# A change to a kernel

A Trainium2 kernel in Tile. Each change is traced through the code before it is run; then its result is given, and at the end why.

## The inputs

From the reference program:

~~~python
D_MODEL = 2048
BATCH = 1
SEQ = 256
DEPTH = 1
RWKV_WIDTH = D_MODEL // 2
RWKV_HEAD_DIM = 64
RWKV_HEADS = RWKV_WIDTH // RWKV_HEAD_DIM
DECAY_LORA = max(32, int(round(1.8 * RWKV_WIDTH ** 0.5 / 32)) * 32)
AAA_LORA = max(32, int(round(1.8 * RWKV_WIDTH ** 0.5 / 32)) * 32)
GATE_LORA = max(32, int(round(0.6 * RWKV_WIDTH ** 0.8 / 32)) * 32)
RWKV_COLS = 3 * RWKV_WIDTH + DECAY_LORA + AAA_LORA + GATE_LORA
RWKV_SPLITS = (RWKV_WIDTH, 2 * RWKV_WIDTH, 3 * RWKV_WIDTH,
               3 * RWKV_WIDTH + DECAY_LORA, 3 * RWKV_WIDTH + DECAY_LORA + AAA_LORA)
GN_EPS = 64e-5
L2_EPS = 1e-12
POOL_WIDTH = D_MODEL // 2
POOL_WINDOWS = (2, 4, 8, 16)
POOL_GROUPS = len(POOL_WINDOWS)
POOL_GROUP_DIM = POOL_WIDTH // POOL_GROUPS
IN_COLS = RWKV_COLS + POOL_WIDTH + 2 * D_MODEL
IN_SPLITS = (RWKV_COLS, RWKV_COLS + POOL_WIDTH, RWKV_COLS + POOL_WIDTH + D_MODEL)
D_FF = int(math.ceil(8 * D_MODEL / 3 / 256)) * 256
MACARON_WEIGHT = 0.5
NORM_EPS = 1e-6
def setup_inputs(seed: int = 0) -> dict:
    key = jax.random.key(seed)
    ks = iter(jax.random.split(key, 40))
    L, D, W = DEPTH, D_MODEL, RWKV_WIDTH
    def nrm(shape, scale):
        return jax.random.normal(next(ks), shape, jnp.float32) * scale
    def gain(shape):
        return 1.0 + nrm(shape, 0.1)
    return {
        'x': nrm((BATCH, SEQ, D), 1.0),
        'ln_ffn1_pre': gain((L, D)),
        'ln_ffn1_post': gain((L, D)),
        'ffn1_gate': nrm((L, D, D_FF), D ** -0.5),
        'ffn1_up': nrm((L, D, D_FF), D ** -0.5),
        'ffn1_down': nrm((L, D_FF, D), D_FF ** -0.5),
        'ln_mix_pre': gain((L, D)),
        'ln_mix_post': gain((L, D)),
        'w_in': nrm((L, D, IN_COLS), D ** -0.5),
        'rwkv_mu': jax.random.uniform(next(ks), (L, RWKV_COLS), jnp.float32),
        'rwkv_w0': jax.random.uniform(next(ks), (L, W), jnp.float32, -6.0, -0.5),
        'rwkv_w2': nrm((L, DECAY_LORA, W), 0.1),
        'rwkv_a0': nrm((L, W), 0.3),
        'rwkv_a2': nrm((L, AAA_LORA, W), 0.1),
        'rwkv_g2': nrm((L, GATE_LORA, W), GATE_LORA ** -0.5),
        'rwkv_k_k': 0.85 + nrm((L, W), 0.1),
        'rwkv_k_a': gain((L, W)),
        'rwkv_r_k': nrm((L, RWKV_HEADS, RWKV_HEAD_DIM), 0.1),
        'rwkv_gn_w': gain((L, W)),
        'rwkv_gn_b': nrm((L, W), 0.01),
        'w_proj_a': nrm((L, W, D), W ** -0.5),
        'pool_w': nrm((L, POOL_GROUPS, POOL_GROUP_DIM, POOL_GROUP_DIM), POOL_GROUP_DIM ** -0.5),
        'pool_scale': gain((L, POOL_WIDTH)),
        'w_proj_b': nrm((L, POOL_WIDTH, D), POOL_WIDTH ** -0.5),
        'w_out': nrm((L, D, D), D ** -0.5),
        'ln_ffn2_pre': gain((L, D)),
        'ln_ffn2_post': gain((L, D)),
        'ffn2_gate': nrm((L, D, D_FF), D ** -0.5),
        'ffn2_up': nrm((L, D, D_FF), D ** -0.5),
        'ffn2_down': nrm((L, D_FF, D), D_FF ** -0.5),
    }
def setup_inputs(seed=0):
    import zlib
    import numpy as np
    out = dict(_drawn_inputs(seed))
    spreads = {}
    factors = {'rwkv_w2': 3.902, 'rwkv_gn_b': 8.0}
    for name, (base, spread) in spreads.items():
        noise = np.random.default_rng([zlib.crc32(name.encode()), seed]).standard_normal(out[name].shape)
        drawn = base * np.exp(spread * noise) if base else spread * noise
        out[name] = jnp.asarray(drawn.astype(out[name].dtype))
    for name, factor in factors.items():
        out[name] = (out[name] * factor).astype(out[name].dtype)
    return out
~~~

## The kernel

This version passes the check below. Parts that the changes do not touch are left out, as marked.

~~~python
import itertools
import math
from contextlib import ExitStack
import concourse.bass as bass
import concourse.tile as tile
from concourse import mybir
from concourse.masks import make_identity
F32 = mybir.dt.float32
F32R = mybir.dt.float32r
AF = mybir.ActivationFunctionType
ALU = mybir.AluOpType
AX = mybir.AxisListType
PSUM = bass.MemoryType.PSUM
P = 128
D = 2048
S = 256
DFF = 5632
NKD = D // P
NKF = DFF // P
W = 1024
NKW = W // P
HD = 64
C = 64
NCH = S // C
RCOLS = 3360
POOL_WINDOWS = (2, 4, 8, 16)
NORM_EPS = 1e-6
GN_EPS = 64e-5
DECAY_C = math.exp(-0.5)
W32_BUFS = 4
WS_BUFS = 5
BOOST = 2000
MM, MC = 0.2265, 0.12
NUNITS = 33
STAG = 10
TB = 4
ROWS = [("ln_mix_pre", 16), ("ln_ffn2_pre", 16), ("mu", 26), ("w0", 8), ("a0", 8),
        ("k_k", 8), ("k_a", 8)]
ROWS2 = [("r_k", 8), ("gn_w", 8), ("gn_b", 8), ("pool_scale", 8)]
class Block:
    def __init__(s, tc, ctx):
        s.tc = tc
        s.nc = nc = tc.nc
        E = ctx.enter_context
        s.n = 0
        s.cp = E(tc.tile_pool(name="cp", bufs=1))
        s.wp = E(tc.tile_pool(name="wp", bufs=3))
        s.up = E(tc.tile_pool(name="up", bufs=NUNITS))
        s.tp = E(tc.tile_pool(name="tp", bufs=TB))
        s.sp = E(tc.tile_pool(name="sp", bufs=4))
        s.dp = E(tc.tile_pool(name="dp", bufs=1, space=bass.MemoryType.DRAM))
        s.pm = E(tc.tile_pool(name="pm", bufs=4, space=PSUM))
        s.pt = E(tc.tile_pool(name="pt", bufs=4, space=PSUM))
        s.ident = s.const([P, P], "ident")
        make_identity(nc, s.ident)
        s.mhalf = s.const([P, 16], "mhalf")
        nc.gpsimd.memset(s.mhalf, -0.5)
    def nm(s, p):
        s.n += 1
        return f"{p}_{s.n}"
    def const(s, shape, name, dt=F32):
        return s.cp.tile(list(shape), dt, tag=name, name=name)
    def unit(s, shape=(P, 1024), dt=F32, p="u"):
        return s.up.tile(list(shape), dt, tag="u", name=s.nm(p))
    def tmp(s, p="t"):
        return s.tp.tile([P, 512], F32, tag="t", name=s.nm(p))
    def rtmp(s, p="r"):
        return s.tp.tile([P, 256], F32, tag="r", name=s.nm(p), bufs=3)
    def small(s, w, tag, bufs=4):
        return s.sp.tile([P, w], F32, tag=tag, name=s.nm(tag), bufs=bufs)
    def psum(s, p="pt"):
        return s.pt.tile([P, 512], F32, tag="pt", name=s.nm(p))
    def load_w(s, w, k0, nk, c0, cw, split=False):
# ... lines 74 to 76 left out
        for j in range(k0, k0 + nk, step):
            n = min(step, k0 + nk - j)
            w32 = s.wp.tile([P, 1024], F32, tag="w32", name=s.nm("w32"), bufs=W32_BUFS)
            wH = s.wp.tile([P, 1024], F32R, tag="wH", name=s.nm("wH"), bufs=WS_BUFS)
            wL = s.wp.tile([P, 1024], F32R, tag="wL", name=s.nm("wL"), bufs=WS_BUFS)
# ... lines 82 to 91 left out
    def split_w(s, fill):
        w32 = s.wp.tile([P, 1024], F32, tag="w32", name=s.nm("w32"), bufs=W32_BUFS)
        wH = s.wp.tile([P, 1024], F32R, tag="wH", name=s.nm("wH"), bufs=WS_BUFS)
        wL = s.wp.tile([P, 1024], F32R, tag="wL", name=s.nm("wL"), bufs=WS_BUFS)
        fill(w32.rearrange("p (a b) -> p a b", a=2))
        s.nc.scalar.copy(wH, w32)
        s.nc.vector.tensor_tensor(out=wL, in0=w32, in1=wH.bitcast(F32), op=ALU.subtract)
        return [t.rearrange("p (a b) -> p a b", a=2) for t in (wH, wL)]
    def mm3(s, ps, aH, aL, bH, bL, start, stop):
        nc = s.nc
        nc.tensor.matmul(ps, aH, bH, start=start, stop=False)
        nc.tensor.matmul(ps, aH, bL, start=False, stop=False)
        nc.tensor.matmul(ps, aL, bH, start=False, stop=stop)
    def gemm_tok(s, w, c0, at, KT, evac, lead=False, trail=False, first=False):
        pss = [s.pm.tile([P, 512], F32, tag="mm", name=s.nm("mm")) for _ in range(2)]
        def do(k, wH, wL, h):
            xH, xL = at(k)
            s.mm3(pss[h], xH[:, h * P:h * P + P], xL[:, h * P:h * P + P], wH, wL,
                  k == 0, k == KT - 1)
# ... lines 111 to 138 left out
    def tok_g(s, w, c0, at, KT, evac):
        pss = [s.pm.tile([P, 512], F32, tag="mm", name=s.nm("mm")) for _ in range(2)]
        for k0 in range(0, KT, 4):
            for k, wH, wL in s.load_w(w, k0, min(4, KT - k0), c0, 512):
                xH, xL = at(k)
                for h in range(2):
                    s.mm3(pss[h], xH[:, h * P:h * P + P], xL[:, h * P:h * P + P], wH, wL,
                          k == 0, k == KT - 1)
                    yield 3 * MM
        with s.tc.high_priority(offset=BOOST):
            for h in range(2):
                evac(h, pss[h])
    def pair_g(s, w, cols, at, KT, kh, evacs):
        pss = [[s.pm.tile([P, 512], F32, tag="mm", name=s.nm("mm")) for _ in range(2)]
               for _ in cols]
        for k0, k1 in ((0, kh), (kh, KT)):
            for i, c0 in enumerate(cols):
                for k, wH, wL in s.load_w(w, k0, k1 - k0, c0, 512):
                    xH, xL = at(k)
                    for h in range(2):
                        s.mm3(pss[i][h], xH[:, h * P:h * P + P], xL[:, h * P:h * P + P],
                              wH, wL, k == 0, k == KT - 1)
                        yield 3 * MM
            yield None
        for i in range(len(cols)):
            for h in range(2):
                evacs[i](h, pss[i][h])
    def ch_g(s, w, c0, cw, at, KT, evac, kstep):
        blocks = [(b, min(P, cw - b)) for b in range(0, cw, P)]
        banks = [s.pm.tile([P, 512], F32, tag="mm", name=s.nm("mc"))
                 for _ in range(0, len(blocks), 2)]
        for k0 in range(0, KT, kstep):
            for k, wH, wL in s.load_w(w, k0, min(kstep, KT - k0), c0, cw):
                xH, xL = at(k)
                for i, (b, m) in enumerate(blocks):
                    o = banks[i // 2][:m, i % 2 * S:i % 2 * S + S]
                    h_, l_ = wH[:, b:b + m], wL[:, b:b + m]
                    one = k == 0 and i % 2 == 0
                    for n, (lh, rh) in enumerate(((h_, xH), (l_, xH), (h_, xL))):
                        s.nc.tensor.matmul(o, lh, rh, start=one and n == 0,
                                           stop=k == KT - 1 and n == 2,
                                           skip_group_check=True)
                    yield 3 * MC
        with s.tc.high_priority(offset=BOOST):
            evac([bk.rearrange("p (i t) -> p i t", i=2) for bk in banks])
    def rstd(s, ss, n):
        nc = s.nc
        t = s.small(1, "rt", bufs=2)
        nc.vector.tensor_reduce(out=t, in_=ss, axis=AX.X, op=ALU.add)
        t2 = s.small(1, "rt2", bufs=2)
        nc.vector.tensor_scalar(out=t2, in0=t, scalar1=1.0 / n, scalar2=NORM_EPS,
                                op0=ALU.mult, op1=ALU.add)
        r = s.small(1, "rs", bufs=8)
        nc.gpsimd.tensor_tensor(out=r, in0=t2, in1=s.mhalf[:, :1], op=ALU.pow)
        return r
    def new_T(s, nu):
        return [(s.unit((P, 4, S), F32R, "xH"), s.unit((P, 4, S), F32R, "xL"))
                for _ in range(nu)]
    @staticmethod
    def T_at(T):
        return lambda k: (T[k // 4][0][:, k % 4], T[k // 4][1][:, k % 4])
    def transpose_split(s, src, T, j, h, gT=None):
        nc = s.nc
        ps = s.psum("tr").rearrange("p (k t) -> p k t", k=4)
# ... lines 203 to 216 left out
    def turn(s, T1, h, src):
        s.nc.vector.transpose(out=T1[:, h * 512:h * 512 + 512], in_=src)
    def shuffle_split(s, T1, T, j):
        nc = s.nc
        x32 = s.unit((P, 4, S), F32, "x32")
        src = T1.rearrange("p (h k j c) -> p h k j c", h=2, k=4, j=4)
        dst = x32.rearrange("p k (h i c) -> p h k i c", h=2, i=4)
        for i in range(4):
            for q in range(4):
                nc.scalar.copy(dst[q * 32:q * 32 + 32, :, :, i],
                               src[i * 32:i * 32 + 32, :, :, q])
        dH, dL = T[j]
        nc.scalar.copy(dH, x32)
        nc.vector.tensor_tensor(out=dL, in0=x32, in1=dH.bitcast(F32), op=ALU.subtract)
    def sumsq(s, src, acc):
        s.nc.scalar.activation(out=s.rtmp("junk").bitcast(mybir.dt.bfloat16), in_=src, func=AF.Square, accum_out=acc)
    def ffn(s, wg, wu, wd, uT, rs, gpost, resid, emit, reload, first=False):
        nc = s.nc
        hT = s.new_T(NKF // 4)
        at = s.T_at(uT)
# ... lines 237 to 239 left out
            def ev_g(h, ps):
                sg = s.tmp("sg")
                nc.scalar.activation(out=sg, in_=ps, func=AF.Sigmoid, scale=rs[h])
                nc.vector.scalar_tensor_tensor(out=sg, in0=ps, scalar=rs[h], in1=sg,
                                               op0=ALU.mult, op1=ALU.mult)
                sig[h] = sg
            def ev_u(h, ps):
                nc.vector.scalar_tensor_tensor(out=sig[h], in0=ps, scalar=rs[h], in1=sig[h],
                                               op0=ALU.mult, op1=ALU.mult)
                s.turn(T1, h, sig[h])
                if h == 1:
                    s.shuffle_split(T1, hT, b)
            s.gemm_tok(wg, b * 512, at, NKD, ev_g, lead=(b == 0), first=first and b == 0)
            s.gemm_tok(wu, b * 512, at, NKD, ev_u)
        s.post(wd, s.T_at(hT), NKF, gpost, 0.5, resid, emit, reload)
    def post(s, wd, at, KT, gpost, fac, resid, emit, reload):
        nc = s.nc
        gb = [s.unit(p="gb") for _ in range(2)]
        fg = [[s.unit(p="fg") for _ in range(2)] for _ in range(2)]
        ss = [s.small(4, "ss") for _ in range(2)]
        def cc_(u, c):
            return u[c // 2][:, (c % 2) * 512:(c % 2) * 512 + 512]
# ... lines 262 to 264 left out
        for c in range(4):
            def ev(h, ps):
# ... lines 267 to 283 left out
                nc.vector.tensor_scalar(out=r2, in0=ss[h][:, 3:4], scalar1=kf,
                                        scalar2=part[h], op0=ALU.mult, op1=ALU.add)
                r = s.small(1, "rs", bufs=8)
                nc.gpsimd.tensor_tensor(out=r, in0=r2, in1=s.mhalf[:, :1], op=ALU.pow)
                rr[h] = r
                for hh, q in ([(0, 0), (0, 1)] if h == 0 else
                              [(1, 0), (1, 1), (0, 2), (0, 3), (1, 2), (1, 3)]):
                    o = cc_(fg[hh], q)
# ... lines 292 to 294 left out
                    emit(hh, q, o)
            s.gemm_tok(wd, c * 512, at, KT, ev, trail=(c == 3))
    def next_pre(s, gT):
        uT = s.new_T(4)
        ss = [s.small(4, "ss2") for _ in range(2)]
        rs = [None, None]
        def emit(h, c, ap):
            s.transpose_split(ap, uT, c, h, gT)
            s.sumsq(ap, ss[h][:, c:c + 1])
            if c == 3:
                rs[h] = s.rstd(ss[h], D)
        return uT, rs, emit
    def setup_mixer(s, prm):
        nc = s.nc
        s.col = {}
        def load_rows(rows, name):
            n = sum(r for _, r in rows)
# ... lines 312 to 315 left out
            for nme, r in rows:
                offs.append((nme, o, r))
                if nme == "mu":
                    nc.sync.dma_start(out=t[o:o + 26, :P],
                                      in_=prm["mu"][:26 * P].rearrange("(k p) -> k p", p=P))
                    nc.sync.dma_start(out=t[o + 26:o + 27, :RCOLS - 26 * P],
                                      in_=prm["mu"][26 * P:].unsqueeze(0))
                    o += 27
                    continue
                nc.sync.dma_start(out=t[o:o + r, :P],
                                  in_=prm[nme].rearrange("(k p) -> k p", p=P))
                o += r
            ps = s.psum("pr")
            nc.tensor.transpose(ps[:, :P], t[:, :P], s.ident)
            ct = s.const([P, o], name)
            nc.vector.tensor_copy(ct, ps[:, :o])
            for nme, o, r in offs:
                s.col[nme] = ct[:, o:o + (27 if nme == "mu" else r)]
        load_rows(ROWS, "cols1")
        load_rows(ROWS2, "cols2")
        omu = s.const([P, 27], "omu")
        nc.vector.tensor_scalar(out=omu, in0=s.col["mu"], scalar1=-1.0, scalar2=1.0,
                                op0=ALU.mult, op1=ALU.add)
        s.col["omu"] = omu
        oka = s.const([P, 8], "oka")
        nc.vector.tensor_scalar(out=oka, in0=s.col["k_a"], scalar1=-1.0, scalar2=1.0,
                                op0=ALU.mult, op1=ALU.add)
        s.col["oka"] = oka
        m = s.mask = s.const([P, 2, C], "mask")
        nc.gpsimd.memset(m, 1.0)
# ... lines 346 to 351 left out
        nc.vector.tensor_reduce(out=s.dup, in_=s.ident.rearrange("p (b d g) -> p d b g", b=4, d=2),
                                axis=AX.XY, op=ALU.add)
        s.bones = s.const([P, P], "bones")
        nc.gpsimd.memset(s.bones, 0.0)
        for h in range(2):
            nc.gpsimd.memset(s.bones[h * 64:h * 64 + 64, h * 64:h * 64 + 64], 1.0)
        s.zb = s.const([P, 2, S + 16], "zb")
        nc.gpsimd.memset(s.zb[:, :, :16], 0.0)
# ... lines 360 to 362 left out
    def shift(s, ps, m, mc, outs):
        nc = s.nc
        n = len(outs)
        z = s.tmp("z").rearrange("p (i t) -> p i t", i=2)[:m, :n]
        nc.vector.tensor_tensor(out=z, in0=ps, in1=s.rsb[:m].unsqueeze(1)
                                .to_broadcast([m, n, S]), op=ALU.mult)
        for i, out in enumerate(outs):
            zm = s.zb[:m, i, 15:]
            nc.scalar.activation(out=zm[:, 1:], in_=z[:, i], func=AF.Copy,
                                 scale=s.col["mu"][:m, mc + i:mc + i + 1])
            nc.vector.scalar_tensor_tensor(out=out, in0=z[:, i],
                                           scalar=s.col["omu"][:m, mc + i:mc + i + 1],
                                           in1=zm[:, :S], op0=ALU.mult, op1=ALU.add)
    def mixer(s, prm, uT, rs, resid, emit, gpost, reload):
        nc = s.nc
        w_in = prm["w_in"]
        at = s.T_at(uT)
        s.rsb = s.const([P, S], "rsb")
        sgb0 = s.unit((P, 2, 512), F32, "sgb0")
        def ev_sig(dst):
            def ev(h, ps):
                nc.scalar.activation(out=dst(h), in_=ps, func=AF.Sigmoid, scale=rs[h])
            return ev
        GA, GB = RCOLS + W, RCOLS + W + D
        s.gemm_tok(w_in, GB, at, NKD, ev_sig(lambda h: sgb0[:, h]), lead=True)
        for h in range(2):
            t = s.tmp("rb")
            nc.vector.tensor_copy(t[:, :P], rs[h].to_broadcast([P, P]))
            ps = s.psum("rb")
            nc.tensor.transpose(ps[:, :P], t[:, :P], s.ident)
            nc.scalar.copy(s.rsb[:, h * P:h * P + P], ps[:, :P])
# ... lines 394 to 398 left out
        def halves(dst, r, lows):
            nc.scalar.copy(dst, r)
            for R in lows:
                nc.vector.tensor_tensor(out=dst[R], in0=r[R], in1=dst[R].bitcast(F32),
                                        op=ALU.subtract)
        def ev_l(banks):
# ... lines 405 to 407 left out
            s.shift(banks[1][:32, :1], 32, 26, [zu[:32]])
            for src, dst, f in ((lo, lz[0], AF.Tanh), (hi, lz[1], AF.Copy)):
                r = s.tmp("zr")[:, :S]
                for R in (lo, hi):
                    nc.scalar.activation(out=r[R], in_=zt[src], func=f)
                halves(dst, r, (hi,))
            r = s.tmp("zr")[:, :S]
            nc.scalar.activation(out=r, in_=zs, func=AF.Sigmoid)
            nc.scalar.copy(lz[2], r)
            nc.vector.tensor_tensor(out=lz[3], in0=r, in1=lz[2].bitcast(F32),
                                    op=ALU.subtract)
            r = s.tmp("zr")[:, :S]
            for b in range(4):
                nc.scalar.activation(out=r[b * 32:b * 32 + 32], in_=zu[:32], func=AF.Sigmoid)
            halves(lz[4], r, (slice(32, 64), slice(96, 128)))
        yT = [[s.unit((P, 4, S), F32R, n_) for n_ in ("yH", "yL")] for _ in range(2)]
        z = [{}, {}]
        def z_g(hf):
            for nme, zc in (("k", 1), ("v", 2), ("r", 0)):
                z[hf][nme] = s.unit((P, 4, S), F32, "z" + nme)
                for b in range(2):
                    c0 = zc * W + hf * 512 + b * 256
                    def ev_z(banks):
                        s.shift(banks[0], P, c0 // P,
                                [z[hf][nme][:, b * 2 + i] for i in range(2)])
                    yield from s.ch_g(w_in, c0, 256, at, NKD, ev_z, 8)
        def chain(hf):
            yield from s.rwkv(hf, z[hf], lz, prm, *yT[hf])
        pT = []
        def at_b(k):
            return pT[k // 2][0][:, k % 2], pT[k // 2][1][:, k % 2]
        msp = s.dp.tile([4, P, 2, 512], F32, tag="msp", name="msp")
        def b_g(c):
            if c == 0:
                sg = [sgb0[:, 0], sgb0[:, 1]]
            else:
                sg = [s.tmp("sgb"), s.tmp("sgb")]
                yield from s.tok_g(w_in, GB + c * 512, at, NKD, ev_sig(lambda h: sg[h]))
            def ev_pb(h, ps):
                nc.vector.tensor_tensor(out=sg[h], in0=ps, in1=sg[h], op=ALU.mult)
                nc.gpsimd.dma_start(out=msp[c, :, h], in_=sg[h])
            yield from s.tok_g(prm["w_proj_b"], c * 512, at_b, NKW, ev_pb)
        def p_g():
            mix = None
            for g, win in enumerate(POOL_WINDOWS):
                mxT = s.unit((P, 2, 2, S), F32R, "mxT")
                yield from s.pool_window(g, win, at, w_in, mxT)
                if g:
                    yield from s.pool_mix(g - 1, mix, prm["pool_w"], pT)
                mix = mxT
            yield from s.pool_mix(3, mix, prm["pool_w"], pT)
        sga = []
        def ga_g(c):
            sg = s.unit((P, 2, 512), F32, "sga")
            sga.append(sg)
            yield from s.tok_g(w_in, GA + c * 512, at, NKD, ev_sig(lambda h: sg[:, h]))
        def at_a(k):
            return yT[k // 4][0][:, k % 4], yT[k // 4][1][:, k % 4]
        mT = s.new_T(4)
        mbs = {}
        def ev_pa(c):
            def ev(h, ps):
                if h == 0:
                    mbs[c] = s.unit((P, 2, 512), F32, "mb")
                    nc.gpsimd.dma_start(out=mbs[c], in_=msp[c])
                sg = sga[c][:, h]
                nc.vector.tensor_tensor(out=sg, in0=ps, in1=sg, op=ALU.mult)
                nc.vector.tensor_tensor(out=sg, in0=sg, in1=mbs[c][:, h], op=ALU.add)
                s.transpose_split(sg, mT, c, h)
            return ev
        pair = s.pair_g(prm["w_proj_a"], (0, 512), at_a, NKW, 4, (ev_pa(0), ev_pa(1)))
        def rest():
            for c in range(3):
                yield from b_g(c)
            yield from z_g(1)
            yield from b_g(3)
            for c in range(4):
                yield from ga_g(c)
            for t in pair:
                if t is None:
                    return
                yield t
        def weave(steps, fill):
            need = 0
            for more in steps:
                need += more
                while need > 0:
                    need -= next(fill, need)
        with s.tc.manual_schedule(engines={mybir.EngineType.PE}):
            for _ in s.ch_g(w_in, 3 * W, 288, at, NKD, ev_l, 4):
                pass
            for g in (z_g(0), p_g()):
                for _ in g:
                    pass
            fill = rest()
            for hf in range(2):
                weave(chain(hf), fill)
            for _ in fill:
                pass
        for _ in pair:
            pass
        for c in range(2, 4):
            s.gemm_tok(prm["w_proj_a"], c * 512, at_a, NKW, ev_pa(c))
        s.post(prm["w_out"], s.T_at(mT), NKD, gpost, 1.0, resid, emit, reload)
    def pool_window(s, g, win, at, w_in, mxT):
        nc = s.nc
        def ev_b(banks):
            nc.vector.tensor_tensor(out=s.zb[:, :, 16:], in0=banks[0],
                                    in1=s.rsb.unsqueeze(1).to_broadcast([P, 2, S]),
                                    op=ALU.mult)
            for i in range(2):
# ... lines 519 to 521 left out
                while st < win:
                    nx = s.tmp("pl")[:, :S + 16]
                    lo = 16 - (win - 2 * st)
                    nc.vector.tensor_tensor(out=nx[:, lo:], in0=cur[:, lo:],
# ... lines 526 to 528 left out
                n = win - 1
                fx = s.small(16, "fx", bufs=1)[:, :n]
                nc.vector.tensor_tensor(out=fx, in0=cur[:, 16:16 + n], in1=s.rcp[:, :n],
                                        op=ALU.mult)
# ... lines 533 to 540 left out
                nc.vector.tensor_tensor(out=mxT[:, 1, i], in0=mx,
                                        in1=mxT[:, 0, i].bitcast(F32), op=ALU.subtract)
        yield from s.ch_g(w_in, RCOLS + g * 256, 256, at, NKD, ev_b, 8)
    def pool_mix(s, g, mxT, pool_w, pT):
        nc = s.nc
        yb = s.unit((P, 2, 2, S), F32R, "yb")
        def ev(banks):
            for i in range(2):
                ps = banks[0][:, i]
                sc = s.col["pool_scale"][:, 2 * g + i:2 * g + i + 1]
                nc.scalar.activation(out=yb[:, 0, i], in_=ps, func=AF.Copy, scale=sc)
                nc.vector.scalar_tensor_tensor(out=yb[:, 1, i], in0=ps, scalar=sc,
                                               in1=yb[:, 0, i].bitcast(F32),
                                               op0=ALU.mult, op1=ALU.subtract)
        yield from s.ch_g(pool_w[g], 0, 256, lambda k: (mxT[:, 0, k], mxT[:, 1, k]), 2, ev,
                          2)
        pT.append((yb[:, 0], yb[:, 1]))
    def rwkv(s, hf, z, lz, prm, yH, yL):
        nc = s.nc
        V, A, G, T = nc.vector, nc.scalar, nc.gpsimd, nc.tensor
        col = lambda nme, i: s.col[nme][:, hf * 4 + i:hf * 4 + i + 1]
        u4 = (P, 4, S)
        hs = slice(hf * 512, hf * 512 + 512)
        cs = lambda i: slice(i * P, (i + 1) * P)
        def reg(n, *shape):
            t = s.R[n]
            if len(shape) == 2:
                return t.rearrange("p (a b) -> p a b", a=shape[0])
            if len(shape) == 3:
                return t.rearrange("p (a b c) -> p a b c", a=shape[0], b=shape[1])
            if len(shape) == 4:
                return t.rearrange("p (a b c d) -> p a b c d", a=shape[0], b=shape[1],
                                   c=shape[2])
            return t
        ch = lambda t: t.rearrange("p i (c t) -> p i c t", c=NCH)
        fl = lambda t: t.rearrange("p i t -> p (i t)")
        gr = lambda t: t.rearrange("p i (c t) -> p (i c) t", c=NCH)
        def fill_l(t):
            for n, nme in enumerate(("w2", "a2")):
                for b in range(2):
                    G.dma_start(out=t[b * 64:b * 64 + 64, n], in_=prm[nme][:, hs])
        lwH, lwL = s.split_w(fill_l)
        def lora(ps, n, q):
            for i in range(2):
                o = cs(2 * q + i)
                T.matmul(ps[:, i], lwH[:, n, o], lz[n], start=True, stop=False)
                T.matmul(ps[:, i], lwL[:, n, o], lz[n], start=False, stop=True)
        sw = reg(0, 4, S)
        yield 4
        for q in range(2):
            ps = s.psum("pw").rearrange("p (i t) -> p i t", i=2)
            lora(ps, 0, q)
            for i in range(2):
                A.activation(out=sw[:, 2 * q + i], in_=ps[:, i], func=AF.Sigmoid,
                             bias=col("w0", 2 * q + i))
        a = reg(2, 4, S)
        for q in range(2):
            ps = s.psum("pa").rearrange("p (i t) -> p i t", i=2)
            lora(ps, 1, q)
            for i in range(2):
                A.activation(out=a[:, 2 * q + i], in_=ps[:, i], func=AF.Sigmoid,
                             bias=col("a0", 2 * q + i))
        pc = reg(4, 4, S)
        one = s.mask[:, 1, C - 1:].to_broadcast([P, C])
        for i in range(4):
            for c in range(0, S, C):
                V.tensor_tensor_scan(out=pc[:, i, c:c + C], data0=one, data1=sw[:, i, c:c + C],
                                     initial=0.0, op0=ALU.mult, op1=ALU.add)
        lam = reg(0, 4, S)
        ilam = reg(1, 4, S)
        A.activation(out=fl(lam), in_=fl(pc), func=AF.Exp, scale=-DECAY_C)
        A.activation(out=fl(ilam), in_=fl(pc), func=AF.Exp, scale=DECAY_C)
        E, O = slice(0, 64), slice(64, 128)
        t5 = (2, NCH, 2, C)
        BK = [reg(7, *t5), reg(8, *t5)]
        AR = [[reg(9, *t5), reg(10, *t5)], [reg(11, *t5), reg(12, *t5)]]
        EVs, ODs = reg(13, 4, NCH, C), reg(14, 4, NCH, C)
        Xrb = reg(5, 16, C)
        Xd = s.R[4][:, :512].rearrange("p (t g) -> p t g", g=16)
        Xo = s.R[4][:, 512:].rearrange("p (g t) -> p g t", g=16)
        BKt = [reg(1, *t5), reg(2, *t5)]
        k, v = z["k"], z["v"]
        vs = reg(10, 4, S)
        vp = lambda t: t.rearrange("p i (a b t) -> p (i a) b t", a=2, b=2)
        for b in range(2):
            A.copy(vp(vs)[:, :, b], vp(v)[:, :, 1 - b])
        for pr in range(2):
            yield 3
            pss = []
            for src in (v, vs):
                ps = s.psum("pV").rearrange("p (i c) -> p i c", i=4)
                for i in range(4):
                    T.transpose(ps[:, i], src[:, i, pr * P:pr * P + P], s.ident)
                pss.append(ps)
            for b in range(2):
                c = 2 * pr + b
                pe, po = pss[1 - b], pss[b]
                A.copy(EVs[O, :, c], pe[O, :, :64])
                A.copy(ODs[E, :, c], po[E, :, 64:])
        kk = reg(3, 4, S)
        sq = reg(4, 4, S)
        for i in range(4):
            A.activation(out=kk[:, i], in_=k[:, i], func=AF.Copy, scale=col("k_k", i))
        A.activation(out=fl(sq), in_=fl(kk), func=AF.Square)
        yield 3
        ps = s.psum("pn")
        for i in range(4):
            for h in range(2):
                T.matmul(ps[:, h * 8 + 2 * i:h * 8 + 2 * i + 2], sq[:, i, h * P:h * P + P],
                         s.bones[:, 0:P:64], start=True, stop=True)
        n1 = s.small(16, "n1", bufs=1)
        V.tensor_scalar(out=n1, in0=ps[:, :16], scalar1=1e-24, scalar2=None, op0=ALU.max)
        n2 = s.small(16, "n2", bufs=1)
        G.tensor_tensor(out=n2, in0=n1, in1=s.mhalf, op=ALU.pow)
        nb = reg(4, 16, 64)
        V.tensor_copy(nb, n2.unsqueeze(2).to_broadcast([P, 16, 64]))
        nbf = nb.rearrange("p a b -> p (a b)")
        yield 8
        for q in range(2):
            ps = s.psum("pk").rearrange("p (i t) -> p i t", i=2)
            for i in range(2):
                for h in range(2):
                    o = h * 512 + (2 * q + i) * P
                    T.transpose(ps[:, i, h * P:h * P + P], nbf[:, o:o + P], s.ident)
            V.tensor_tensor(out=kk[:, 2 * q:2 * q + 2], in0=kk[:, 2 * q:2 * q + 2], in1=ps,
                            op=ALU.mult)
        k2 = reg(5, 4, S)
        for i in range(4):
            A.activation(out=k2[:, i], in_=a[:, i], func=AF.Identity, scale=col("k_a", i),
                         bias=col("oka", i))
        V.tensor_tensor(out=fl(k2), in0=fl(k2), in1=fl(k), op=ALU.mult)
        r = z["r"]
        qb = reg(6, 4, S)
        for i in range(4):
            V.scalar_tensor_tensor(out=qb[:, i], in0=r[:, i], scalar=col("r_k", i),
                                   in1=k2[:, i], op0=ALU.mult, op1=ALU.mult)
        lc = s.small(16, "lc", bufs=1)
        V.tensor_copy(lc, gr(lam)[:, :, C - 1])
        lc4 = lc.rearrange("p (i c) -> p i c", i=4)
        V.tensor_tensor(out=fl(a), in0=fl(kk), in1=fl(a), op=ALU.mult)
        for q in range(2):
            i2 = slice(2 * q, 2 * q + 2)
            for h, R in ((0, E), (1, O)):
                g8 = lambda t, sl: t[R, :, :, sl].rearrange("p i c t -> p (i c) t")
                V.tensor_tensor(out=g8(BK[q], h), in0=gr(a[R, i2]), in1=gr(ilam[R, i2]),
                                op=ALU.mult)
                V.tensor_tensor(out=g8(BK[q], 1 - h), in0=gr(k2[R, i2]), in1=gr(ilam[R, i2]),
                                op=ALU.mult)
                aa = g8(AR[q][h], 0)
                V.scalar_tensor_tensor(out=aa[:, :, 1:], in0=gr(kk[R, i2])[:, :, 1:],
                                       scalar=-1.0, in1=gr(lam[R, i2])[:, :, :C - 1],
                                       op0=ALU.mult, op1=ALU.mult)
                V.tensor_scalar(out=aa[:, :, :1], in0=gr(kk[R, i2])[:, :, :1], scalar1=-1.0,
                                scalar2=None, op0=ALU.mult)
                V.tensor_tensor(out=g8(AR[q][h], 1), in0=gr(r[R, i2]), in1=gr(lam[R, i2]),
                                op=ALU.mult)
        for t in (yH, yL):
            A.copy(t[:, 0, :1], s.ident[:, :1])
        mb = s.mask.unsqueeze(1)
        for q in range(2):
            ar, bk = AR[q], BK[q]
            for i in range(2):
                g4 = slice(8 * q + 4 * i, 8 * q + 4 * i + 4)
                yield ((16, 0), (3, 4))[q][i]
                pAs = [s.psum("pA").rearrange("p (c j t) -> p c j t", c=NCH, j=2)
                       for _ in range(2)]
                for c in range(NCH):
                    for h, R in ((0, E), (1, O)):
                        T.matmul(pAs[h][:, c], bk[R, i, c], ar[h][R, i, c], start=True,
                                 stop=True)
                for h, R, RK in ((0, E, O), (1, O, E)):
                    ps = pAs[h]
                    for o in (0, 32):
                        A.copy(Xd[h * 64 + o:h * 64 + o + 32, :, g4]
                               .rearrange("p t g -> p g t"),
                               ps[h * 64 + o:h * 64 + o + 32, :, 0, o:o + 32])
                    A.copy(Xo[h * 64:h * 64 + 32, g4], ps[h * 64:h * 64 + 32, :, 0, 32:])
                    V.tensor_tensor(out=Xrb[R, g4], in0=ps[R, :, 1],
                                    in1=mb[R, :, 1].to_broadcast([64, NCH, C]), op=ALU.mult)
                    V.tensor_tensor(out=ar[h][RK, i], in0=ps[RK],
                                    in1=mb[RK].to_broadcast([64, NCH, 2, C]), op=ALU.mult)
            yield (5, 4)[q]
            pBs = [s.psum("pB").rearrange("p (i c t) -> p i c t", i=2, c=NCH)
                   for _ in range(2)]
            for i in range(2):
# ... lines 726 to 733 left out
        for q in range(2):
            pb = s.psum("pb").rearrange("p (i t) -> p i t", i=2)
            for i in range(2):
                T.matmul(pb[:, i], s.bones, qb[:, 2 * q + i], start=True, stop=True)
            V.tensor_tensor(out=qb[:, 2 * q:2 * q + 2], in0=pb, in1=v[:, 2 * q:2 * q + 2],
                            op=ALU.mult)
        G.memset(EVs[E, :, 0], 0.0)
        G.memset(ODs[O, :, 0], 0.0)
        wt = reg(3, 32, 32)
        tw = s.R[0][:, :512].rearrange("p (s t) -> p s t", s=16)
        V.transpose(out=wt, in_=Xd.unsqueeze(2).to_broadcast([P, 32, 2, 16]))
        G.memset(tw, 0.0)
        for d in range(2):
            A.copy(s.R[0][:, d:512:34], s.dup[:, d:d + 1].to_broadcast([P, 16]))
        for kq in range(31):
            n, m = kq // 2 + 1, 31 - kq
            pr = s.rtmp("pr")[:, :n * m].rearrange("p (a b) -> p a b", a=n)
            V.tensor_tensor(out=pr, in0=wt[:, kq + 1:, kq].unsqueeze(1).to_broadcast([P, n, m]),
                            in1=tw[:, :n, kq:kq + 1].to_broadcast([P, n, m]), op=ALU.mult)
            V.tensor_tensor(out=tw[:, :n, kq + 1:], in0=tw[:, :n, kq + 1:], in1=pr,
                            op=ALU.add)
        tt = reg(7, 16, C)
        t11 = s.R[3][:, :512].rearrange("p (s g) -> p s g", g=16)
        td = s.R[3][:, 512:].rearrange("p (g t) -> p g t", g=16)
        m1 = s.R[0][:, 512:].rearrange("p (g t) -> p g t", g=16)
        V.transpose(out=t11, in_=tw)
        V.transpose(out=td, in_=t11.rearrange("p s g -> p g s"))
        for b in (1, 3, 0, 2):
            R = slice(b * 32, b * 32 + 32)
            o = (b % 2) * 32
            A.copy(tt[R, :, o:o + 32], td[R])
        for h in range(2):
            G.memset(tt[h * 64 + 32:h * 64 + 64, :, :32], 0.0)
        yield 42
        ps = s.psum("pM").rearrange("p (g t) -> p g t", g=16)
        for g in range(16):
            for h in range(2):
                T.matmul(ps[h * 64 + 32:h * 64 + 64, g],
                         Xo[h * 64:h * 64 + 32, g],
                         t11[h * 64:h * 64 + 32, :, g], start=True, stop=True)
        A.copy(m1[32:64], ps[32:64])
        V.tensor_copy(m1[96:128], ps[96:128])
        yield 3.5
        ps = s.psum("pX").rearrange("p (g t) -> p g t", g=16)
        for g in range(16):
            for h in range(2):
                R = slice(h * 64 + 32, h * 64 + 64)
                T.matmul(ps[h * 64:h * 64 + 32, g], m1[R, g], tt[R, g, 32:64],
                         start=True, stop=True)
        A.copy(tt[0:32, :, 32:64], ps[0:32])
        V.tensor_copy(tt[64:96, :, 32:64], ps[64:96])
        def fill_g(t):
            G.dma_start(out=t[:, 0], in_=prm["g2"][:P, hs])
            for b in range(4):
                G.dma_start(out=t[b * 32:b * 32 + 32, 1], in_=prm["g2"][P:, hs])
        gH, gL = s.split_w(fill_g)
        A.copy(gH[64:, 1], gL[64:, 1].bitcast(F32))
        yn = reg(3, 4, NCH, C)
        v4 = lambda ps: ps[:, :256].rearrange("p (i t) -> p i t", i=4)
        for c in range(NCH):
            yield 1.8 if c else 2.8
            pu = v4(s.psum("pU"))
            for i in range(4):
                for R, h, ev in ((E, 0, EVs), (O, 1, ODs)):
                    T.matmul(pu[R, i], AR[i // 2][h][:, i % 2, c, 0], ev[:, i, c],
                             start=True, stop=True)
            eo = ((c + 1) % 2) * 512
            ea_ = s.R[0][:, eo:eo + 512].rearrange("p (h i t) -> p h i t", h=2, i=4)
# ... lines 802 to 805 left out
            yield 1.6
            pa = v4(s.psum("pSa"))
            for i in range(4):
                for R in (E, O):
                    T.matmul(pa[R, i], tt[R, i * NCH + c], us[R, i], start=True, stop=True)
            V.tensor_copy(ea_[E, 0], pa[E])
            A.copy(ea_[O, 1], pa[O])
            yield 1.7
            if c < NCH - 1:
                pS = v4(s.psum("pS"))
                for i in range(4):
                    for R, h in ((E, 0), (O, 1)):
                        T.matmul(pS[R, i], BKt[i // 2][:, i % 2, c, h], ea_[:, h, i],
                                 start=True, stop=True)
                st = s.rtmp("st").rearrange("p (i t) -> p i t", i=4)
                for R, ev in ((E, EVs), (O, ODs)):
                    V.tensor_tensor(out=st[R], in0=pS[R], in1=ev[R, :, c], op=ALU.add)
                    V.tensor_tensor(out=ev[R, :, c + 1], in0=st[R],
                                    in1=lc4[R, :, c:c + 1].to_broadcast([64, 4, C]),
                                    op=ALU.mult)
            py = v4(s.psum("pY"))
            for i in range(4):
                for R, h, ev in ((E, 0, EVs), (O, 1, ODs)):
                    T.matmul(py[R, i], AR[i // 2][h][:, i % 2, c, 1], ev[:, i, c],
                             start=i == 0, stop=False, skip_group_check=True)
            for i in range(4):
                for R, h in ((E, 0), (O, 1)):
                    T.matmul(py[R, i], Xrb[R, i * NCH + c], ea_[R, h, i],
                             start=False, stop=i == 3, skip_group_check=True)
            s1 = s.small(4, "g1", bufs=2)
            V.tensor_reduce(out=s1, in_=py, axis=AX.X, op=ALU.add)
            V.tensor_scalar(out=s1, in0=s1, scalar1=1.0 / HD, scalar2=None, op0=ALU.mult)
            yc = yn[:, :, c]
            V.tensor_tensor(out=yc, in0=py, in1=s1.unsqueeze(2).to_broadcast([P, 4, C]),
                            op=ALU.subtract)
            ysq = s.rtmp("ysq").rearrange("p (i t) -> p i t", i=4)
            A.activation(out=ysq, in_=yc, func=AF.Square)
            s2 = s.small(4, "g2", bufs=2)
            V.tensor_reduce(out=s2, in_=ysq, axis=AX.X, op=ALU.add)
            V.tensor_scalar(out=s2, in0=s2, scalar1=1.0 / HD, scalar2=GN_EPS,
                            op0=ALU.mult, op1=ALU.add)
            s3 = s.small(4, "g3", bufs=2)
            G.tensor_tensor(out=s3, in0=s2, in1=s.mhalf[:, :4], op=ALU.pow)
            V.tensor_tensor(out=yc, in0=yc, in1=s3.unsqueeze(2).to_broadcast([P, 4, C]),
                            op=ALU.mult)
        yield 3
        pgs = []
        for q in range(2):
            pg = s.psum("pg").rearrange("p (i t) -> p i t", i=2)
            for i in range(2):
                o = cs(2 * q + i)
                s.mm3(pg[:, i], gH[:, 0, o], gL[:, 0, o], lz[2], lz[3], True, False)
                T.matmul(pg[:, i], gH[:, 1, o], lz[4], start=False, stop=True)
            pgs.append(pg)
        yield 5
        for q in range(2):
            pg = pgs[q]
            pt = s.psum("pT").rearrange("p (i t) -> p i t", i=2)
            for i in range(2):
                for c in range(NCH):
                    for R in (E, O):
                        T.matmul(pt[R, i, c * C:(c + 1) * C], yn[R, 2 * q + i, c],
                                 s.ident[R, R], start=True, stop=True)
            for i in range(2):
                ii = 2 * q + i
                V.scalar_tensor_tensor(out=qb[:, ii], in0=pt[:, i], scalar=col("gn_w", ii),
                                       in1=qb[:, ii], op0=ALU.mult, op1=ALU.add)
                V.scalar_tensor_tensor(out=qb[:, ii], in0=qb[:, ii], scalar=col("gn_b", ii),
                                       in1=pg[:, i], op0=ALU.add, op1=ALU.mult)
            A.copy(yH[:, 2 * q:2 * q + 2], qb[:, 2 * q:2 * q + 2])
            V.tensor_tensor(out=yL[:, 2 * q:2 * q + 2], in0=qb[:, 2 * q:2 * q + 2],
                            in1=yH[:, 2 * q:2 * q + 2].bitcast(F32), op=ALU.subtract)
def kernel_body(tc, x, ln_ffn1_pre, ln_ffn1_post, ffn1_gate, ffn1_up, ffn1_down,
                      ln_mix_pre, ln_mix_post, w_in, rwkv_mu, rwkv_w0, rwkv_w2, rwkv_a0,
                      rwkv_a2, rwkv_g2, rwkv_k_k, rwkv_k_a, rwkv_r_k, rwkv_gn_w, rwkv_gn_b,
                      w_proj_a, pool_w, pool_scale, w_proj_b, w_out, ln_ffn2_pre,
                      ln_ffn2_post, ffn2_gate, ffn2_up, ffn2_down, out):
    nc = tc.nc
    prm = dict(w_in=w_in[0], mu=rwkv_mu[0], w0=rwkv_w0[0], w2=rwkv_w2[0], a0=rwkv_a0[0],
               a2=rwkv_a2[0], g2=rwkv_g2[0], k_k=rwkv_k_k[0], k_a=rwkv_k_a[0],
               r_k=rwkv_r_k[0].rearrange("h d -> (h d)"), gn_w=rwkv_gn_w[0],
               gn_b=rwkv_gn_b[0], pool_w=pool_w[0], pool_scale=pool_scale[0],
               w_proj_a=w_proj_a[0], w_proj_b=w_proj_b[0], w_out=w_out[0],
               ln_mix_pre=ln_mix_pre[0], ln_ffn2_pre=ln_ffn2_pre[0])
    with ExitStack() as ctx:
        s = Block(tc, ctx)
        xs = [[s.unit(p="x") for _ in range(2)] for _ in range(2)]
        def at_tok(u):
            return lambda h, c: u[h][c // 2][:, (c % 2) * 512:(c % 2) * 512 + 512]
        for h in range(2):
            for c in range(4):
# ... lines 897 to 899 left out
        nc.sync.dma_start(out=gr, in_=ln_ffn1_pre[0].rearrange("(k p) -> k p", p=P))
        ps = s.psum("pg1")
        nc.tensor.transpose(ps[:, :16], gr, s.ident[:16, :16])
        g1 = s.const([P, 16], "g1")
# ... lines 904 to 908 left out
        s.setup_mixer(prm)
        uT2, rs2, pre2 = s.next_pre(s.col["ln_mix_pre"])
        xr = [[s.unit(p="xr") for _ in range(2)] for _ in range(2)]
        def load_to(dst, src):
            def f():
                for h in range(2):
                    for c in range(2):
                        nc.gpsimd.dma_start(out=dst[h][c],
                                            in_=src(h)[:, c * 1024:c * 1024 + 1024])
            return f
        hsp = s.dp.tile([2, 2, P, D], F32, tag="hsp", name="hsp")
        def emit1(h, c, ap):
            pre2(h, c, ap)
            nc.gpsimd.dma_start(out=hsp[0, h, :, c * 512:c * 512 + 512], in_=ap)
# ... lines 923 to 927 left out
        def emit2(h, c, ap):
            pre3(h, c, ap)
            nc.gpsimd.dma_start(out=hsp[1, h, :, c * 512:c * 512 + 512], in_=ap)
        s.mixer(prm, uT2, rs2, at_tok(h1), emit2, ln_mix_post[0],
                load_to(h1, lambda h: hsp[0, h]))
        def emit(h, c, ap):
            nc.sync.dma_start(out=out[0, h * P:h * P + P, c * 512:c * 512 + 512], in_=ap)
        s.ffn(ffn2_gate[0], ffn2_up[0], ffn2_down[0], uT3, rs3, ln_ffn2_post[0],
              at_tok(h2), emit, load_to(h2, lambda h: hsp[1, h]))
_INS = ["x", "ln_ffn1_pre", "ln_ffn1_post", "ffn1_gate", "ffn1_up", "ffn1_down", "ln_mix_pre",
# ... lines 938 to 941 left out
_OUTS = [((1, S, D), "float32")]
def kernel(**inputs):
# ... lines 944 to 950 left out
    for name in _INS:
        a = _np.ascontiguousarray(inputs[name])
        arrays[f"in_{name}_dram"] = a
        args.append(nc.dram_tensor(f"in_{name}_dram", a.shape, _mybir.dt.from_np(a.dtype),
                                   kind="ExternalInput").ap())
    for i, (shape, dtype) in enumerate(_OUTS):
        dt = _mybir.dt.from_np(_np.dtype(dtype))
        args.append(nc.dram_tensor(f"out_{i}_dram", shape, dt, kind="ExternalOutput").ap())
# ... lines 959 to 964 left out
~~~

## The check

Each version is built for the chip and then run in the instruction-level simulator with its race detector on. The run must end, and the outputs must be finite and agree with the reference within bounds. A version can fail by a data race, a semaphore race, a deadlock, NaN or inf, wrong values, a read of memory that it has not written, or a refusal by the build. The simulator fills memory that was never written with NaN and refuses most reads of bytes that still belong to an earlier tile. Tile gives a tile its slot at its first write; tiles of one tag take their slots in the order in which the code first writes them, while other ready work may be reordered; a deadlock over slots is found when the kernel is built. The race detector takes semaphore waits and drains, with what follows from them, as order. Queue order serves between TensorE's matmuls and transposes, except in the row-tile case below; on another engine it does not order a compute instruction's write after an earlier compute instruction's read, whatever the distance. It also counts as data races, when nothing orders them, two engines on one PSUM bank and 32-partition quadrant, reads included; two matmuls from different row tiles of one tiling mode into one bank and quadrant; and two Pool instructions in which different Q7 cores both read or both write the same 16 partitions, the cores being counted from each operand's start partition. A wait on an engine's compute instruction covers its earlier compute instructions. Most reads of SBUF or PSUM bytes last written under another tensor's name are refused, padding included.

## Change 1, to the kernel above

~~~diff
--- before.py
+++ after.py
@@ -437,12 +437,12 @@
         def at_b(k):
             return pT[k // 2][0][:, k % 2], pT[k // 2][1][:, k % 2]
         msp = s.dp.tile([4, P, 2, 512], F32, tag="msp", name="msp")
-        def b_g(c):
-            if c == 0:
-                sg = [sgb0[:, 0], sgb0[:, 1]]
-            else:
-                sg = [s.tmp("sgb"), s.tmp("sgb")]
-                yield from s.tok_g(w_in, GB + c * 512, at, NKD, ev_sig(lambda h: sg[h]))
+        sgb = {0: [sgb0[:, 0], sgb0[:, 1]]}
+        def gb_g(c):
+            sg = sgb[c] = [s.tmp("sgb"), s.tmp("sgb")]
+            yield from s.tok_g(w_in, GB + c * 512, at, NKD, ev_sig(lambda h: sg[h]))
+        def pb_g(c):
+            sg = sgb[c]
             def ev_pb(h, ps):
                 nc.vector.tensor_tensor(out=sg[h], in0=ps, in1=sg[h], op=ALU.mult)
                 nc.gpsimd.dma_start(out=msp[c, :, h], in_=sg[h])
@@ -455,6 +455,8 @@
                 if g:
                     yield from s.pool_mix(g - 1, mix, prm["pool_w"], pT)
                 mix = mxT
+            yield None
+            yield from gb_g(1)
             yield from s.pool_mix(3, mix, prm["pool_w"], pT)
         sga = []
         def ga_g(c):
@@ -477,10 +479,14 @@
             return ev
         pair = s.pair_g(prm["w_proj_a"], (0, 512), at_a, NKW, 4, (ev_pa(0), ev_pa(1)))
         def rest():
-            for c in range(3):
-                yield from b_g(c)
+            yield from pg
+            yield from pb_g(0)
+            yield from pb_g(1)
+            yield from gb_g(2)
+            yield from pb_g(2)
             yield from z_g(1)
-            yield from b_g(3)
+            yield from gb_g(3)
+            yield from pb_g(3)
             for c in range(4):
                 yield from ga_g(c)
             for t in pair:
@@ -496,7 +502,8 @@
         with s.tc.manual_schedule(engines={mybir.EngineType.PE}):
             for _ in s.ch_g(w_in, 3 * W, 288, at, NKD, ev_l, 4):
                 pass
-            for g in (z_g(0), p_g()):
+            pg = p_g()
+            for g in (z_g(0), iter(pg.__next__, None)):
                 for _ in g:
                     pass
             fill = rest()
@@ -585,6 +592,12 @@
                 o = cs(2 * q + i)
                 T.matmul(ps[:, i], lwH[:, n, o], lz[n], start=True, stop=False)
                 T.matmul(ps[:, i], lwL[:, n, o], lz[n], start=False, stop=True)
+        k, v = z["k"], z["v"]
+        kk = reg(3, 4, S)
+        sq = reg(4, 4, S)
+        for i in range(4):
+            A.activation(out=kk[:, i], in_=k[:, i], func=AF.Copy, scale=col("k_k", i))
+        A.activation(out=fl(sq), in_=fl(kk), func=AF.Square)
         sw = reg(0, 4, S)
         yield 4
         for q in range(2):
@@ -619,7 +632,19 @@
         Xd = s.R[4][:, :512].rearrange("p (t g) -> p t g", g=16)
         Xo = s.R[4][:, 512:].rearrange("p (g t) -> p g t", g=16)
         BKt = [reg(1, *t5), reg(2, *t5)]
-        k, v = z["k"], z["v"]
+        yield 2.5
+        ps = s.psum("pn")
+        for i in range(4):
+            for h in range(2):
+                T.matmul(ps[:, h * 8 + 2 * i:h * 8 + 2 * i + 2], sq[:, i, h * P:h * P + P],
+                         s.bones[:, 0:P:64], start=True, stop=True)
+        n1 = s.small(16, "n1", bufs=1)
+        V.tensor_scalar(out=n1, in0=ps[:, :16], scalar1=1e-24, scalar2=None, op0=ALU.max)
+        n2 = s.small(16, "n2", bufs=1)
+        G.tensor_tensor(out=n2, in0=n1, in1=s.mhalf, op=ALU.pow)
+        nb = reg(4, 16, 64)
+        V.tensor_copy(nb, n2.unsqueeze(2).to_broadcast([P, 16, 64]))
+        nbf = nb.rearrange("p a b -> p (a b)")
         vs = reg(10, 4, S)
         vp = lambda t: t.rearrange("p i (a b t) -> p (i a) b t", a=2, b=2)
         for b in range(2):
@@ -637,25 +662,7 @@
                 pe, po = pss[1 - b], pss[b]
                 A.copy(EVs[O, :, c], pe[O, :, :64])
                 A.copy(ODs[E, :, c], po[E, :, 64:])
-        kk = reg(3, 4, S)
-        sq = reg(4, 4, S)
-        for i in range(4):
-            A.activation(out=kk[:, i], in_=k[:, i], func=AF.Copy, scale=col("k_k", i))
-        A.activation(out=fl(sq), in_=fl(kk), func=AF.Square)
-        yield 3
-        ps = s.psum("pn")
-        for i in range(4):
-            for h in range(2):
-                T.matmul(ps[:, h * 8 + 2 * i:h * 8 + 2 * i + 2], sq[:, i, h * P:h * P + P],
-                         s.bones[:, 0:P:64], start=True, stop=True)
-        n1 = s.small(16, "n1", bufs=1)
-        V.tensor_scalar(out=n1, in0=ps[:, :16], scalar1=1e-24, scalar2=None, op0=ALU.max)
-        n2 = s.small(16, "n2", bufs=1)
-        G.tensor_tensor(out=n2, in0=n1, in1=s.mhalf, op=ALU.pow)
-        nb = reg(4, 16, 64)
-        V.tensor_copy(nb, n2.unsqueeze(2).to_broadcast([P, 16, 64]))
-        nbf = nb.rearrange("p a b -> p (a b)")
-        yield 8
+        yield 4.5
         for q in range(2):
             ps = s.psum("pk").rearrange("p (i t) -> p i t", i=2)
             for i in range(2):
~~~

### Trace

1. The hunks in order.
 - Hunk 1 splits `b_g` into `gb_g(c)` (gate into two `s.tmp("sgb")`, tag "t", kept in dict `sgb`) and `pb_g(c)` (projection, `msp` store).
 - Hunk 2 puts `yield None` and `yield from gb_g(1)` before `pool_mix(3, ...)` in `p_g`.
 - Hunk 3 reorders `rest()`: remainder of `pg`, `pb_g(0)`, `pb_g(1)`, `gb_g(2)`, `pb_g(2)`, `z_g(1)`, `gb_g(3)`, `pb_g(3)`.
 - Hunk 4 runs `pg` through `iter(pg.__next__, None)`.
 - Hunk 5 moves `kk` (R[3]) and `sq` (R[4]) to before the first yield of `rwkv`.
 - Hunk 6 moves the "pn" matmuls, n1, n2 and nb (R[4]) to before `vs`, behind `yield 2.5`.
 - Hunk 7 deletes the old place, and `yield 3` / `yield 8` become a single `yield 4.5`.

2. Generator plumbing. `iter(pg.__next__, None)` stops when `pg` yields None, once, after `pool_window(3)` and `pool_mix(2)`. `yield from pg` in `rest()` resumes at `gb_g(1)`. `rest` is a closure called after `pg = p_g()`, so the name is bound. Could a None reach `need -= next(fill, need)`? The only None in `pg` has been swallowed already, and the one from `pair` ends `rest`. All values left are floats. `pT` gets its fourth entry at the end of `pool_mix(3)`, before `pb_g(0)` reads `pT[3]` through `at_b(6)` and `at_b(7)`.

3. Tag "t", four slots. `gb_g(1)` holds two until `pb_g(1)`. What else writes a "t" tile in between? `pool_mix` uses a unit, `pb_g(0)` uses `sgb0`, and printed `rwkv` lines use `rtmp` (tag "r"). `shift` with its `s.tmp("z")` comes back only in `z_g(1)`, after `pb_g(2)`. At most two stay held, so no slot cycle shows here.

4. Tag "u", 33 slots. mxT of window 3 now lives until `pool_mix(3)`, beside `sgb0`, and yH/yL of half 0 may be written meanwhile. Does this exceed the passing peak? Later, `z_g(1)` adds three units with all four yb still live and with mxT and `sgb0` gone. With half 0's v still live, the three extra units early (mxT, `sgb0`, v) are no more than the three later. Tag "mm": `gb_g(1)` takes two banks and `pool_mix(3)` one, serially in the fill. Neither raises the peak.

5. R[4] in `rwkv`. Hunk 5 writes `A.activation(out=fl(sq), ...)` with `sq = reg(4, 4, S)`. Between that and the "pn" matmul stands unchanged code: `pc = reg(4, 4, S)` followed by `V.tensor_tensor_scan(out=pc[:, i, c:c + C], ...)` for i = 0..3 and c = 0, 64, 128, 192. Is this another buffer? `reg` returns views of `s.R[n]`, so both are R[4] and all 1024 columns are replaced. Then `T.matmul(..., sq[:, i, h * P:h * P + P], s.bones[:, 0:P:64], ...)` reads cumulative sigmoid sums, not squares. Dependencies on R[4] follow the written order, so there is no race, and the numbers are finite. n1 becomes the sum over 64 channels of pc; the reciprocal root n2 then scales kk wrongly. Late in a chunk pc sums many steps, so kk shrinks by a clear factor. This is a wrong value in half 0 and half 1, seen only at the final comparison.

6. R[3] early. kk now sits in R[3] from the start; between there and "pk" only R[0], R[1], R[2], R[4], R[10], R[13], R[14] are written. For half 1 the earlier user is `yn`, last read by the "pT" matmuls, written earlier in the code on the same tile. That one closes.

7. Now the order in which fill is emitted against chain(1). `weave` pulls fill only up to the sum of the chain's yields, so a z tile must have been emitted before `rwkv(1)` reads it. Chain yields now, before `r = z["r"]`: 4 + 2.5 + 3 + 3 + 4.5 = 17 (before: 4 + 3 + 3 + 3 + 8 = 21). After it: 16 + 0 + 5 + 3 + 4 + 4 = 32; 42 + 3.5 = 45.5; chunks 2.8 + 3 × 1.8 + 4 × 1.6 + 4 × 1.7 = 21.4; 3 + 5 = 8. The total is 123.9, against 127.9 before. Lines 726 to 733 and 802 to 805 are left out; any yield in them would add to it.

8. Fill costs. `tok_g` with KT 16 yields 32 × 0.6795 = 21.744; KT 8 gives 10.872. `ch_g` of 256 columns yields 0.36 per block and k: 16 × 2 × 0.36 = 11.52, so each z tile costs 23.04; `pool_mix` gives 1.44. New fill before `z_g(1)`: 21.744 + 1.44 + 10.872 + 10.872 + 21.744 + 10.872 = 77.544. Then k ends at 100.58, v at 123.62, r's first block at 135.14 and r's second block at 146.66.
 - Old fill: 76.104 before `z_g(1)`, r done at 145.22.

9. Reads in chain(1). k is read before the first yield, with fill at 123.9 or a little more: done at 100.58, closed. `z["v"]` exists as a key, and its second block's costs end at 123.62; its evacuation runs on the next pull, and v is first read after 6.5 more of need. Closed too.
 - r: old read, by the printed yields, at 127.9 + 21 = 148.9, after 145.22, so the passing code had it complete. The new read comes, by the printed yields, at 123.9 + 17 = 140.9, plus at most one step of overshoot per weave (0.68 each), so below 142.3. The second r block ends at 146.66 and its evacuation runs only after that.

10. Followed to the failure. At `V.scalar_tensor_tensor(out=qb[:, i], in0=r[:, i], ...)` for i = 0, 1 the first block, evacuated after 135.14, has written `z[1]["r"][:, 0:2]`. For i = 2, 3 the write `s.shift(banks[0], P, c0 // P, [z[hf][nme][:, b * 2 + i] ...])` with b = 1 has not been emitted. Tile then sees the read first and the write second, so it orders the write after the read. The read takes columns 512 to 1023 of a unit given its slot by b = 0: bytes of an earlier unit, or never-written memory. The later `in0=gr(r[R, i2])` for q = 1 reads the same half.

11. Does manual PE order rescue it? `manual_schedule` fixes PE to the code's order, and the dependency itself comes from that order, so no schedule puts the missing write first. It is no deadlock either: the r block's matmuls do not depend on the qb read, only their evacuation waits for it.

12. Weighing. Two faults hold on every schedule: the norm computed from pc (wrong values, seen at the end) and half 1 reading r's upper half before it is written (stops the run when executed). The second is met first. It rests on no sizeable yields, about 4.4 or more, in the left-out lines of the chain; if they existed, the wrong norm would be left. The forecast is a read of unwritten or stale bytes.

Verdict before the run: it reads memory that it has not written, or goes out of bounds (chance of passing: 2 in 100).

### Result

The version read memory that it had not written, or went out of bounds.

~~~text
RuntimeError: Attempt to read data for sbuf tensor zr_1585_9374 (id: 1455) accessed memory that's potentially conflicting with
  - zv_1160_6398 (line 64, 
~~~

## Trying a fix

Steps 9 and 10 found it: the refused read is of zr_1585_9374, half 1's r; its slot still holds zv_1160_6398, likely half 0's v (message cut there). The fill must finish r before its read, at need 140.9 by the printed yields. Step 5's overwritten squares need a region other than R[4] until "pn".

~~~diff
--- before.py
+++ after.py
@@ -484,6 +484,6 @@
             yield from pb_g(1)
             yield from gb_g(2)
+            yield from z_g(1)
             yield from pb_g(2)
-            yield from z_g(1)
             yield from gb_g(3)
             yield from pb_g(3)
@@ -595,5 +595,5 @@
         k, v = z["k"], z["v"]
         kk = reg(3, 4, S)
-        sq = reg(4, 4, S)
+        sq = reg(5, 4, S)
         for i in range(4):
             A.activation(out=kk[:, i], in_=k[:, i], func=AF.Copy, scale=col("k_k", i))
~~~

With `pb_g(2)` behind `z_g(1)`, r's last block costs end at 135.79, before the read at 140.9 by the printed yields, and the next pull evacuates it. Two "t" tiles stay held across `z_g(1)`, leaving two of four for `shift`. R[5] is untouched until `k2`, after "pn" has read the squares; `nb` still replaces `pc` after the exponentials. The left-out definition of `s.R` and the 33-unit count are the remaining risks, modest because `z_g(1)` moves only 10.87 earlier. Chance of passing: 86 in 100.

The patched version passed the check.

The pass confirms the two edits together; neither ran alone, and the patched version was not run on a chip. The swap puts r's write before its read, and `sq = reg(5, 4, S)` keeps the squares until "pn": both faults are cured and the change's other moves stay. Given up is the adjacency of `gb_g(2)` and `pb_g(2)`, with two "t" tiles held across `z_g(1)`. Placing `z_g(1)` ahead of both `gb_g(2)` and `pb_g(2)` would hold none.

## Why change 1 failed

Tile takes dependencies from the order in which the code emits the instructions, so a read emitted ahead of its write does not wait for that write, and the check refuses most reads of an earlier tile's bytes, this one included. Before the change, the same read of r stood at need 148.9 by the printed yields, after 145.224.

The same rule governs the squares: dependencies on a region keep the order of its views but not the earlier contents. Before the change, `sq` was written and read after `pc` was done with R[4].

A chip would be harmed by both: stale data enters `qb`, and wrong norms enter `kk`.

The trace in hindsight. The forecast was right. Steps 5 and 8 to 10 hold: the run stopped at the read of r that steps 8 to 10 place ahead of its write. Step 7 left the unprinted lines 726 to 733 and 802 to 805 open, and step 12 conceded that about 4.4 of hidden yields would undo the finding; the result bears out that they did not. The first run stopped without showing the fault of step 5, and since both edits ran together, no run showed it alone. The patched version has neither fault.

To carry over. When yields of a woven generator are removed or its fill is reordered, sum the emitted fill before each read of a tile the fill writes, down to the last block. When a write moves up, look for another view of the same region written before its reader.
